# A change to a kernel

A Trainium2 kernel in raw Bass. Each change is traced through the code before it is run; then its result is given, and at the end why.

## The inputs

From the reference program:

~~~python
D_MODEL = 1024
BATCH = 1
SEQ = 512
DEPTH = 2
DEC_BATCH = 8
DEC_SEQ = 8
PAST_LEN = 4096
PAGE_SIZE = 128
D_MIX = D_MODEL
D_HALF = D_MIX // 2
LRU_HEADS = 8
LRU_HEAD_DIM = D_HALF // LRU_HEADS
LRU_CONV = 4
RG_C = 8.0
SC_CONV = 3
FFN_CONV = 3
D_FF = 2816
N_IN = 5 * D_HALF
EPS = 1e-6
kernel_name = "hybrid_rglru_shortconv_convffn_step"
_drawn_inputs = setup_inputs
def setup_inputs(seed: int = 0) -> dict:
    key = jax.random.key(seed)
    ks = iter(jax.random.split(key, 40))
    nrm = lambda shape, s: jax.random.normal(next(ks), shape, jnp.float32) * s
    d = {}
    d["x_prompt"] = nrm((BATCH, SEQ, D_MODEL), 1.0)
    d["x_sample"] = nrm((DEC_BATCH, DEC_SEQ, D_MODEL), 1.0)
    d["c_prompt"] = nrm((BATCH, D_MODEL), 1.0)
    d["c_sample"] = nrm((DEC_BATCH, D_MODEL), 1.0)
    d["state_lru_h"] = nrm((DEPTH, DEC_BATCH, D_HALF), 0.5)
    d["state_lru_conv"] = nrm((DEPTH, DEC_BATCH, LRU_CONV - 1, D_HALF), 0.5)
    d["state_sc_conv"] = nrm((DEPTH, DEC_BATCH, SC_CONV - 1, D_HALF), 0.5)
    d["state_ffn_conv"] = nrm((DEPTH, DEC_BATCH, FFN_CONV - 1, D_FF), 0.5)
    d["w_ada"] = nrm((DEPTH, D_MODEL, 6 * D_MODEL), 0.5 * D_MODEL ** -0.5)
    d["b_ada"] = nrm((DEPTH, 6 * D_MODEL), 0.01)
    d["norm1_g"] = 1.0 + nrm((DEPTH, D_MODEL), 0.01)
    d["norm2_g"] = 1.0 + nrm((DEPTH, D_MODEL), 0.01)
    d["w_in"] = nrm((DEPTH, D_MODEL, N_IN), D_MODEL ** -0.5)
    d["lru_conv_w"] = nrm((DEPTH, LRU_CONV, D_HALF), LRU_CONV ** -0.5)
    d["lru_conv_b"] = nrm((DEPTH, D_HALF), 0.01)
    d["lru_wa"] = nrm((DEPTH, LRU_HEADS, LRU_HEAD_DIM, LRU_HEAD_DIM), LRU_HEAD_DIM ** -0.5)
    d["lru_ba"] = nrm((DEPTH, D_HALF), 0.01)
    d["lru_wx"] = nrm((DEPTH, LRU_HEADS, LRU_HEAD_DIM, LRU_HEAD_DIM), LRU_HEAD_DIM ** -0.5)
    d["lru_bx"] = nrm((DEPTH, D_HALF), 0.01)
    u = jax.random.uniform(next(ks), (DEPTH, D_HALF), jnp.float32, 0.9, 0.999)
    a0 = u ** (1.0 / RG_C)
    d["lru_lambda"] = jnp.log(a0) - jnp.log1p(-a0)
    d["sc_conv_w"] = nrm((DEPTH, SC_CONV, D_HALF), SC_CONV ** -0.5)
    d["w_out"] = nrm((DEPTH, D_MIX, D_MODEL), D_MIX ** -0.5)
    d["ffn_w_up"] = nrm((DEPTH, D_MODEL, 2 * D_FF), D_MODEL ** -0.5)
    d["ffn_conv_w"] = nrm((DEPTH, FFN_CONV, D_FF), FFN_CONV ** -0.5)
    d["ffn_w_down"] = nrm((DEPTH, D_FF, D_MODEL), D_FF ** -0.5)
    d["final_g"] = 1.0 + nrm((D_MODEL,), 0.01)
    return d
def setup_inputs(seed=0):
    import zlib
    import numpy as np
    out = dict(_drawn_inputs(seed))
    spreads = {}
    factors = {'norm1_g': 3.772,
     'norm2_g': 26.719,
     'lru_ba': 43.319,
     'lru_bx': 30.467,
     'final_g': 31.062,
     'lru_conv_b': 4.554}
    for name, (base, spread) in spreads.items():
        noise = np.random.default_rng([zlib.crc32(name.encode()), seed]).standard_normal(out[name].shape)
        drawn = base * np.exp(spread * noise) if base else spread * noise
        out[name] = __import__('jax').numpy.asarray(drawn.astype(out[name].dtype))
    for name, factor in factors.items():
        out[name] = (out[name] * factor).astype(out[name].dtype)
    return out
~~~

## The kernel

This version passes the check below. Parts that the changes do not touch are left out, as marked.

~~~python
from contextlib import ExitStack
import concourse.bass as bass
from concourse import mybir
F32 = mybir.dt.float32
F32R = mybir.dt.float32r
ALU = mybir.AluOpType
ACT = mybir.ActivationFunctionType
P = 128
EPS = 1e-6
RG_C = 8.0
def hybrid_trunk_kernel(nc, a, o):
    L, D = a["w_ada"].shape[:2]
    SEQ = a["x_prompt"].shape[1]
    NB, TS = a["x_sample"].shape[:2]
    DH = a["lru_lambda"].shape[1]
    DFF = a["ffn_conv_w"].shape[2]
    HD = a["lru_wa"].shape[2]
    KX, KH, KF = D // P, DH // P, DFF // P
    HALF = (SEQ + NB * TS) // 2
    HP, HB = SEQ // 2, NB // 2
    HS = HALF - HP
    TOK = 2 * HALF
    PADS = 3
    SB0, SW = PADS + SEQ, PADS + TS
    PADW = SB0 + NB * SW
    NJ = 1 + NB
    GROUPS = [8, 8, KF - 16]
    NST_ = NB * TS
    assert (KX, KH, KF, HALF, NJ) == (8, 4, 22, 288, 9)
    V_BADA, V_N1, V_N2, V_CW, V_CB, V_BA, V_BX, V_LAM, V_SW = 0, 48, 56, 64, 80, 84, 88, 92, 96
    V_FW, V_SH, V_SLC, V_SSC, V_SF, V_SP, V_NSP, VN = 108, 174, 206, 302, 366, 718, 722, 726
    VT = [(0, 108, 4, 0), (1, 98, 4, 108), (2, 96, 4, 206), (3, 64, 4, 302),
          (4, 128, 5, 0), (5, 128, 5, 128), (6, 96, 5, 256)]
    N_LCS, N_SCS, N_HS, N_LCP, N_SCP, N_HP, N_FP, N_FS, NN = 0, 96, 160, 192, 204, 212, 216, 260, 612
    NST = [(0, 96), (96, 96), (192, 68), (260, 128), (388, 128), (516, 96)]
    NSO = [("lru_conv_s", 0, 0, 96, 0), ("sc_conv_s", 1, 0, 64, 0), ("lru_h_s", 1, 64, 32, 0),
# ... lines 37 to 39 left out
    T_CS, T_HS, T_BS, T_GL, T_WOUT = 4, 8, 12, 16, 20
    T_UP, T_DN = [28, 52, 76], [44, 68, 88]
    TL, PL = 96, 48
    MOD_SH1, MOD_G1, MOD_SH2, MOD_SC2, MOD_G2 = 0, 16, 24, 32, 40
    MOD_SC1 = 8
    with ExitStack() as ctx:
        def sb(name, shape, dt=F32):
            return ctx.enter_context(nc.sbuf_tensor(name, shape, dt))
        def sem(name):
            return ctx.enter_context(nc.semaphore(name))
        X = sb("X", [P, KX, 2, HALF])
        NH = sb("norm_hi", [P, KX, 2, HALF], F32R)
        NL = sb("norm_lo", [P, KX, 2, HALF], F32R)
        MH = sb("mid_hi", [P, 8, 2, HALF], F32R)
        ML = sb("mid_lo", [P, 8, 2, HALF], F32R)
        RAW = sb("w_raw", [P, 2, 8, 256])
        WH = sb("w_hi", [P, 2, 8, 256], F32R)
        WL = sb("w_lo", [P, 2, 8, 256], F32R)
        AW = sb("ada_w", [P, 2048])
        CT = sb("silu_c", [P, KX, 32])
        VEC = sb("vec", [P, L, VN])
        CUR = sb("vec_now", [P, VN])
        MOD = sb("mod", [P, 6 * KX, NJ])
        GS = sb("gain", [P, KX, NJ])
        BNEXT = sb("bias_next", [P, 16])
        ADS = sb("ada_rows", [P, 512])
        BLK = sb("gate_w", [P, 2, KH, P])
        IDN = sb("ident", [P, P])
        ONE = sb("ones", [P, P])
        AVG = sb("avg", [P, 1])
        EPST = sb("eps", [P, 1])
        STD = sb("std", [P, 6])
        RST = sb("rstd", [P, 6])
        NS = sb("new_states", [P, NN])
        SMALL = sb("small", [P, 160])
        XTMP = sb("x_tmp", [P, 2, NST_])
        WORK = sb("work", [P, 15 * PADW])
        def wk(i):
            return WORK[:, i * PADW:(i + 1) * PADW]
        CIN = [wk(0), wk(1)]
        XC = [wk(2 + c) for c in range(KH)]
        Z = [wk(6 + c) for c in range(KH)]
        TR, TI, TT = wk(10), wk(11), wk(12)
        HID = [wk(13), wk(14)]
        UC, GE = [wk(2), wk(3)], [wk(4), wk(5)]
        ACC = wk(14)[:, 0:TOK]
        SQ = [wk(11)[:, 0:TOK], wk(12)[:, 0:TOK]]
        SQ0 = [NS[:, 0:TOK], CUR[:, 0:TOK]]
        RSS = wk(4)[:, 0:TOK]
        T1 = [wk(3)[:, 0:TOK], wk(5)[:, 0:TOK]]
        DIAG = WORK[:, 13 * PADW:13 * PADW + 6 * P].rearrange("p (i n) -> p i n", i=6)
        NSR = WORK[:, 7 * PADW:7 * PADW + 6 * P].rearrange("p (i n) -> p i n", i=6)
        FGB = WORK[:, 0:D]
        XROW = WORK[:, 0:6 * D].rearrange("p (a n) -> p a n", a=6)
        VROW = WORK[:, 6 * D:6 * D + 15 * P].rearrange("p (a n) -> p a n", a=15)
        RAWF = [RAW[:, i].rearrange("p k n -> p (k n)") for i in range(2)]
        EARLY = [(AW[:], None), (RAWF[0], None), (RAWF[1], None), (WORK[:, 0:2048], None), (WORK[:, 2048:4096], None),
                 (WORK[:, 4096:6144], None), (AW[:], 0), (WORK[:, 0:2048], 3)]
        YROW = [RAW[:, i // 2].rearrange("p k n -> p (k n)")[:, (i % 2) * D:(i % 2 + 1) * D] for i in range(4)] \
            + [AW[:, 0:D], AW[:, D:2 * D]]
        PS = ctx.enter_context(nc.psum_tensor("ps", [P, 8, 512], F32))
        B_R, B_I, B_MISC, B_ADA = 4, 5, 6, 7
        def halves(t):
            return t[:, 0:TOK].rearrange("p (h n) -> p h n", h=2)
        def pr(t3):
            return t3[:, :, 0:HP]
        def sm(t3):
            return t3[:, :, HP:HALF].rearrange("p h (b t) -> p h b t", t=TS)
        def pp(t):
            return t[:, PADS:SB0].rearrange("p (h n) -> p h n", h=2)
        def spad(t):
            return t[:, SB0:PADW].rearrange("p (b n) -> p b n", b=NB)
        def sp4(t):
            return t[:, SB0:PADW].rearrange("p (h b n) -> p h b n", h=2, b=HB)[:, :, :, PADS:SW]
        def slot(s):
            return PS[:, 2 * s:2 * s + 2, 0:HALF]
        def perseq(v):
            return v.rearrange("p (h b u) -> p h b u", h=2, u=1).broadcast_to([P, 2, HB, TS])
        def token_tiles():
            return [(i, i // 2, (i % 2) * P, P) if i < 4 else (i, i - 4, HP, HS) for i in range(6)]
        tile_done = sem("tile_done")
        psum_free = [sem("psum_free0"), sem("psum_free1")]
        raw_full = [sem("raw_full0"), sem("raw_full1")]
        hi_done, lo_done = sem("hi_done"), sem("lo_done")
        ada_w_full, ada_slices = sem("ada_w_full"), sem("ada_slices")
        ada_rows_ready, ada_cols_done, mod_ready = sem("ada_rows_ready"), sem("ada_cols_done"), sem("mod_ready")
        blk_full, gate_done, gate_read, xc_ready = sem("blk_full"), sem("gate_done"), sem("gate_read"), sem("xc_ready")
# ... lines 127 to 130 left out
        x_ready, sq_ready, acc_ready = sem("x_ready"), sem("sq_ready"), sem("acc_ready")
        stat_done, std_ready, diag_ready, rs_done = sem("stat_done"), sem("std_ready"), sem("diag_ready"), sem("rs_done")
# ... lines 133 to 142 left out
        NVEC = 16
        block = ctx.enter_context(nc.Block())
        def done(l, t):
            return l * TL + t + 5
        def read(l, t):
            return l * (TL // 2) + t // 2 + 2
        def vectors(engine, l):
            def rows(name):
                return a[name][l].rearrange("(k p) -> k p", p=P)
# ... lines 152 to 181 left out
            def load(p, s, src):
                src = src.rearrange("o (k p) c -> p (o k) c", p=P)
                sp.wait_ge(lo_done, p + 1)
                sp.dma_start(RAW[:, s, 0:src.shape[1], :], src).then_inc(raw_full[s], 16)
# ... lines 186 to 230 left out
            def ada_load(n, l, r, k):
                chunk = l * KX + k
                pool.wait_ge(ada_slices, n + 1)
                pool.dma_start(AW[:], a["w_ada"].rearrange("l (k p) c -> (l k) p c", p=P)
                               [bass.ds(chunk, 1), :, r * 2048:(r + 1) * 2048]
                               .rearrange("o p c -> p (o c)")).then_inc(ada_w_full, 16)
# ... lines 237 to 256 left out
        def _(pe):
            T = nc.tensor
# ... lines 259 to 261 left out
            def chunk(i, s, k, xh, xl, start, stop):
                r, c = i // 2, (i % 2) * P
                for h in range(2):
                    out = PS[:, 2 * s + h, 0:HALF]
                    T.matmul(out, WH[:, r, k, c:c + P], xh[:, k, h, :], start=start, stop=False)
                    T.matmul(out, WH[:, r, k, c:c + P], xl[:, k, h, :], start=False, stop=False)
                    last = T.matmul(out, WL[:, r, k, c:c + P], xh[:, k, h, :], start=False, stop=stop)
                return last
            def tile(pair, i, xh, xl, order, ready=None):
                if i % 2 == 0:
                    pe.wait_ge(lo_done, pair + (i // 2 + 3))
                pe.wait_ge(psum_free[i % 2], pair + (i // 2 + 1))
                for j, k in enumerate(order):
                    if ready is not None:
                        pe.wait_ge(ready[0], ready[1] + (j + 1))
                    last = chunk(i, i % 2, k, xh, xl, j == 0, j == len(order) - 1)
                last.then_inc(tile_done, 1)
            def first_quad(pair, ready, rs):
                half = KX // 2
                for k, tiles in [(k, range(4)) for k in range(half)] + \
                        [(k, t) for t in ((0, 1), (2, 3)) for k in range(half, KX)]:
                    if 0 in tiles:
                        pe.wait_ge(norm_ready, ready + (k + 1))
                    for i in tiles:
                        if k == 0:
                            if i % 2 == 0:
                                pe.wait_ge(lo_done, pair + (i // 2 + 3))
                            if i < 2:
                                pe.wait_ge(psum_free[i], pair + 1)
                            if i == 3:
                                pe.wait_ge(rs_copied, rs)
                        last = chunk(i, i, k, NH, NL, k == 0, k == KX - 1)
                        if k == KX - 1:
                            last.then_inc(tile_done, 1)
            def ada_slice(n, k):
                src = EARLY[k][0] if n is None else AW
                if n is None:
                    pe.wait_ge(early_full[k], 16)
                else:
                    pe.wait_ge(ada_w_full, (n - KX) * 16 + 16)
                for g in range(4):
                    last = T.matmul(PS[32 * g:32 * g + 32, B_ADA, :], CT[:, k, :], src[:, g * 512:(g + 1) * 512],
                                    start=(k == 0), stop=(k == KX - 1))
                last.then_inc(ada_slices, 1)
            def ada_turn(m):
                pe.wait_ge(ada_rows_ready, m)
                for q in range(4):
                    last = T.transpose(PS[:, B_MISC, q * P:(q + 1) * P], ADS[:, q * P:(q + 1) * P], IDN[:])
                last.then_inc(ada_cols_done, 1)
            def norm_stats(m):
                pe.wait_ge(acc_ready, m)
                for i, h, t0, w in token_tiles():
                    last = T.matmul(PS[0:w, B_ADA, i:i + 1], ACC[:, h * HALF + t0:h * HALF + t0 + w], AVG[:],
                                    start=True, stop=True)
                last.then_inc(stat_done, 1)
            def norm_spread(m):
                pe.wait_ge(diag_ready, m)
                for i, h, t0, w in token_tiles():
                    last = T.matmul(PS[:, 6 + h, t0:t0 + w], ONE[0:w, :], DIAG[0:w, i, 0:w], start=True, stop=True)
                last.then_inc(rs_done, 1)
            pe.wait_ge(ident_ready, 4)
            pe.wait_ge(c_in, 32)
            T.transpose(PS[:, B_MISC, 0:72], VROW[0:72, 14, :], IDN[0:72, 0:72]).then_inc(c_cols, 1)
            pe.wait_ge(x_in, 48)
            for k in range(KX):
# ... lines 327 to 331 left out
            for l in range(L):
                pe.wait_ge(v_in[l], 16 * NVEC)
                if l:
                    pe.wait_ge(x_ready, KX // 2)
                for i, n, b, c in VT:
                    last = T.transpose(PS[:, b - 4 * l, c:c + n], VROW[0:n, 7 * l + i, :], IDN[0:n, 0:n])
                last.then_inc(v_cols, 1)
            norm_stats(1)
            pe.wait_ge(c_ready, 1)
            pe.wait_ge(std_ready, 1)
            for k in range(KX):
                ada_slice(None, k)
            ada_turn(1)
            with pe.Fori(0, L) as l:
                pe.wait_ge(mod_ready, l * 3 + 1)
                norm_spread(l * 2 + 1)
                first_quad(l * PL, l * 16, l * 2 + 1)
                for t in range(4, T_UP[0]):
                    if t < T_WOUT:
                        tile(l * PL + t // 4 * 2, t % 4, NH, NL, range(KX))
                    else:
                        tile(l * PL + t // 4 * 2, t % 4, MH, ML, [4, 5, 6, 7, 0, 1, 2, 3],
                             (mid_ready, l * 30) if t == T_WOUT else None)
                    if t in (12, 20):
                        if t == 12:
                            pe.wait_ge(gate_read, l * 8 + 4)
                        ada_turn(l * 3 + (2 if t == 12 else 3))
                    i, k = (t - 4) // 8, (t - 4) % 8
# ... lines 360 to 364 left out
                    if t in (9, 11, 13, 15):
# ... lines 366 to 373 left out
                        for m, b in ((0, B_R), (1, B_I)):
                            T.matmul(PS[:, b, :], BLK[:, m, c, :], XC[c][:, PADS:SB0], start=True, stop=True)
                            T.matmul(PS[:, B_MISC, m * NST_:(m + 1) * NST_], BLK[:, m, c, :],
                                     spad(XC[c])[:, :, PADS:SW], start=True, stop=True).then_inc(gate_done, 1)
                pe.wait_ge(ada_rows_ready, l * 3 + 4)
                norm_stats(l * 2 + 2)
                pe.wait_ge(mod_ready, l * 3 + 3)
                norm_spread(l * 2 + 2)
                first_quad(l * PL + T_UP[0] // 2, l * 16 + 8, l * 2 + 2)
                made = 8
                for g, K in enumerate(GROUPS):
# ... lines 385 to 393 left out
                    if g == 2:
                        pe.wait_ge(ns_ready, l + 1)
                        pe.wait_ge(mod_ready, l * 3 + 4)
                        for i, (c0, n) in enumerate(NST):
                            last = T.transpose(PS[0:n, B_MISC if i < 4 else B_R, (i % 4) * P:(i % 4 + 1) * P],
                                               NS[:, c0:c0 + n], IDN[:])
                        last.then_inc(ns_rows, 1)
                        for i in range(4):
                            tile(l * PL + T_DN[g] // 2 + 2, i, MH, ML, range(K))
                    made += K
                pe.wait_ge(ns_read, l * 6 + 6)
                norm_stats(l * 2 + 3)
            for i, h, t0, w in token_tiles():
                s = i % 3
                if i >= 3:
                    pe.wait_ge(y_rows, i - 2)
                for k in range(KX):
                    last = T.transpose(PS[0:w, 2 * s + k // 4, (k % 4) * P:(k % 4 + 1) * P], X[:, k, h, t0:t0 + w], IDN[:])
                last.then_inc(y_cols, 1)
        @block.scalar
        def _(act):
            A = nc.scalar.activation
            vectors(act, 0)
            def split(l, n, q=0):
                s = n % 2
                act.wait_ge(raw_full[s], l * (8 * PL) + q * 16 + 16 * (n // 2 + 1))
                act.wait_ge(tile_done, l * TL + q * 4 + (2 * n + 2))
                A(WH[:, s], RAW[:, s], ACT.Copy).then_inc(hi_done, 1)
            def ada_rows(m, first=False):
                act.wait_ge(ada_slices, m * 8 + 1)
                if not first:
                    act.wait_ge(ada_cols_done, m - 1)
                A(ADS[:], PS[:, B_ADA, :], ACT.Copy).then_inc(ada_rows_ready, 1)
            def std(m):
                act.wait_ge(stat_done, m)
                A(STD[:, 0:4], PS[:, B_ADA, 0:4], ACT.Sqrt, bias=EPST[:])
                A(STD[0:HS, 4:6], PS[0:HS, B_ADA, 4:6], ACT.Sqrt, bias=EPST[0:HS, :]).then_inc(std_ready, 1)
            def square(n, m):
                act.wait_ge(x_ready, n + (m + 1))
                A(halves(SQ[m % 2]), X[:, m], ACT.Square).then_inc(sq_ready, 1)
            def norm_round(m, n, sh):
                for k in range(KX):
                    act.wait_ge(t1_ready, n + (k + 1))
                    if k == 1:
                        A(halves(RSS), PS[:, 6:8, 0:HALF], ACT.Copy).then_inc(rs_copied, 1)
                    A(pr(NH[:, k]), pr(halves(T1[k % 2])), ACT.Identity, scale=GS[:, k, 0:1], bias=MOD[:, sh + k, 0:1])
                    act.wait_ge(norm_f, n + (k + 1))
                    A(NH[:, k, :, HP:HALF], halves(HID[k % 2])[:, :, HP:HALF], ACT.Copy).then_inc(norm_hi, 1)
# ... lines 442 to 467 left out
            with act.Fori(0, L) as l:
# ... lines 469 to 487 left out
                def gates(c):
                    if c:
                        act.wait_ge(scan_ready, l * 4 + c)
                    act.wait_ge(gate_done, l * 8 + (2 * c + 3))
                    for m, (row, b, v) in enumerate(((TR, B_R, V_BA), (TI, B_I, V_BX))):
                        bias = CUR[:, v + c:v + c + 1]
                        A(row[:, PADS:SB0], PS[:, b, :], ACT.Sigmoid, bias=bias)
                        A(spad(row)[:, :, PADS:SW], PS[:, B_MISC, m * NST_:(m + 1) * NST_].rearrange("p (b t) -> p b t", t=TS),
                          ACT.Sigmoid, bias=bias).then_inc(gate_read, 1)
                    act.wait_ge(gate_read, l * 8 + (2 * c + 2))
                    A(TT[:, PADS:], TR[:, PADS:], ACT.Tanh, scale=CUR[:, V_SP + c:V_SP + c + 1])
                    A(TR[:, PADS:], TR[:, PADS:], ACT.Exp, scale=CUR[:, V_NSP + c:V_NSP + c + 1]).then_inc(lru_act, 1)
                def root(c):
                    act.wait_ge(m2_ready, l * 4 + (c + 1))
                    A(TT[:, PADS:], TT[:, PADS:], ACT.Sqrt).then_inc(lru_act, 1)
                def sc_round(c):
                    act.wait_ge(psum_free[c % 2], read(l, T_BS + c))
                    A(MH[:, 4 + c], halves(HID[c % 2]), ACT.Copy).then_inc(prod_hi, 1)
# ... lines 506 to 533 left out
                split(l, 11)
                act.preload_act_table(ACT.Sqrt)
                for m in range(KX):
                    if m == 7:
                        ada_rows(l * 3 + 4)
                    square(l * 16 + 4, m)
                    if m in (1, 3, 5):
                        split(l, 12 + m // 2)
                std(l * 2 + 2)
                split(l, T_UP[0] // 2 + 1)
                act.preload_act_table(ACT.Gelu_apprx_tanh)
                norm_round(l * 2 + 2, l * 16 + 8, MOD_SH2)
# ... lines 546 to 561 left out
                for g, K in enumerate(GROUPS):
# ... lines 563 to 573 left out
                    else:
                        act.preload_act_table(ACT.Sqrt)
                        for m in range(KX):
                            square(l * 16 + 12, m)
                            if m in (1, 3):
                                split(l, nd + 2 + m // 2)
                            if m == 5:
# ... lines 581 to 583 left out
                                for i, (c0, n) in enumerate(NST):
                                    A(NSR[0:n, i, :], PS[0:n, B_MISC if i < 4 else B_R, (i % 4) * P:(i % 4 + 1) * P],
                                      ACT.Copy).then_inc(ns_read, 1)
                        std(l * 2 + 3)
                    made += K
        @block.vector
        def _(dve):
            V = nc.vector
            class Steps:
                base, n = 0, 0
                def __call__(self, ins):
                    ins.then_inc(dve_step, 1)
                    self.n += 1
                    dve.wait_ge(dve_step, self.base + self.n)
# ... lines 598 to 601 left out
            def split(l, n, q=0):
                s = n % 2
                dve.wait_ge(hi_done, l * PL + q * 2 + (n + 1))
                V.tensor_tensor(WL[:, s], RAW[:, s], WH[:, s].bitcast(F32), ALU.subtract).then_inc(lo_done, 1)
            def low(dst_lo, src, hi, signal):
                V.tensor_tensor(dst_lo, src, hi.bitcast(F32), ALU.subtract).then_inc(signal, 1)
            def product(row, g2, g4, src, signal):
                V.tensor_tensor(pr(halves(row)), g2, pr(src), ALU.mult)
                V.tensor_tensor(sm(halves(row)), g4, sm(src), ALU.mult).then_inc(signal, 1)
            def modulation(m, c0, bias):
                dve.wait_ge(ada_cols_done, m)
                out = MOD[:, c0:c0 + 16, :].rearrange("p (g q) j -> p g q j", g=4)
                src = PS[:, B_MISC, :].rearrange("p (q g j) -> p g q j", q=4, g=4)[:, :, :, 0:NJ]
                b = bias.rearrange("p (g q u) -> p g q u", g=4, u=1).broadcast_to([P, 4, 4, NJ])
                V.tensor_tensor(out, src, b, ALU.add).then_inc(mod_ready, 1)
            def gains(c0, v):
                step(V.tensor_scalar(GS[:], MOD[:, c0:c0 + KX, :], 1.0, None, ALU.add))
                g = CUR[:, v:v + KX].rearrange("p (k u) -> p k u", u=1).broadcast_to([P, KX, NJ])
                step(V.tensor_tensor(GS[:], GS[:], g, ALU.mult))
            def sum_square(n, m, sq=SQ):
                dve.wait_ge(sq_ready, n + (m + 1))
                if m == 0:
                    ins = V.tensor_copy(ACC, sq[0])
                else:
                    ins = V.tensor_tensor(ACC, ACC, sq[m % 2], ALU.add)
                if m < KX - 1:
                    step(ins)
                else:
                    ins.then_inc(acc_ready, 1)
            def rstd(m):
                dve.wait_ge(std_ready, m)
                step(V.reciprocal(RST[:], STD[:]))
            def diag(m):
                V.tensor_tensor(DIAG, IDN[:].rearrange("p (u n) -> p u n", u=1).broadcast_to([P, 6, P]),
                                RST[:].rearrange("p (i u) -> p i u", u=1).broadcast_to([P, 6, P]),
                                ALU.mult).then_inc(diag_ready, 1)
            def normalise(m, n, sh):
                def scaled(k):
                    rs = PS[:, 6:8, 0:HALF] if k < 2 else halves(RSS)
                    V.tensor_tensor(halves(T1[k % 2]), X[:, k], rs, ALU.mult).then_inc(t1_ready, 1)
                    dve.wait_ge(t1_ready, n + (k + 1))
                dve.wait_ge(rs_done, m)
                scaled(0)
                for k in range(KX):
                    f, t = halves(HID[k % 2]), halves(T1[k % 2])
                    V.tensor_tensor(sm(f), sm(t), perseq(GS[:, k, 1:NJ]), ALU.mult)
                    step(V.tensor_scalar(pr(f), pr(t), GS[:, k, 0:1], MOD[:, sh + k, 0:1], ALU.mult, ALU.add))
                    V.tensor_tensor(sm(f), sm(f), perseq(MOD[:, sh + k, 1:NJ]), ALU.add).then_inc(norm_f, 1)
                    if k < KX - 1:
                        if k == 1:
                            dve.wait_ge(rs_copied, m)
                        scaled(k + 1)
                    dve.wait_ge(norm_hi, n + (k + 1))
                    low(NL[:, k], halves(HID[k % 2]), NH[:, k], norm_ready)
            def residual(wait, s, xm, mod, free, signal=None):
                dve.wait_ge(tile_done, wait)
                V.scalar_tensor_tensor(out=pr(xm), in0=pr(slot(s)), scalar=mod(0, 1), in1=pr(xm),
                                       op0=ALU.mult, op1=ALU.add)
                tmp = XTMP[:, s].rearrange("p (h b t) -> p h b t", h=2, t=TS)
                V.tensor_tensor(tmp, sm(slot(s)), perseq(mod(1, NJ)), ALU.mult).then_inc(psum_free[s], 1)
                dve.wait_ge(psum_free[s], free)
                ins = V.tensor_tensor(sm(xm), sm(xm), tmp, ALU.add)
                if signal is None:
                    step(ins)
                else:
                    ins.then_inc(signal, 1)
            def conv3(out, row, w):
                step(V.tensor_scalar(out[:, PADS:], row[:, PADS:], w(2), None, ALU.mult))
                for k in range(2):
                    ins = V.scalar_tensor_tensor(out=out[:, PADS:], in0=row[:, k + 1:PADW - 2 + k], scalar=w(k),
                                                 in1=out[:, PADS:], op0=ALU.mult, op1=ALU.add)
                    if k == 0:
                        step(ins)
                return ins
# ... lines 676 to 681 left out
            for k in range(KX):
                if k % 2 == 0:
                    dve.wait_ge(x_cols, k + 1)
                    V.tensor_copy(X[:, k], slot(0)).then_inc(x_ready, 1)
                if k:
                    sum_square(0, k - 1, SQ0)
            sum_square(0, KX - 1, SQ0)
            dve.wait_ge(lam_e, 1)
            E, Zs, Z2, Q, M0 = (SMALL[:, c:c + 8] for c in (88, 96, 104, 112, 120))
            step(V.tensor_scalar(Q, E, 2.0, None, ALU.add))
# ... lines 692 to 701 left out
                step(V.scalar_tensor_tensor(out=m0, in0=q0, scalar=2.0, in1=m0, op0=ALU.mult, op1=ALU.add))
                step(V.tensor_scalar(VEC[:, l, V_SP:V_SP + 4], m0, RG_C, None, ALU.mult))
                step(V.tensor_scalar(VEC[:, l, V_NSP:V_NSP + 4], m0, -RG_C, None, ALU.mult))
            rstd(1)
            modulation(1, MOD_SH1, VEC[:, 0, 0:16])
            step(V.tensor_copy(CUR[:], VEC[:, 0, :]))
            dve.wait_ge(mod_ready, 1)
# ... lines 709 to 719 left out
            with dve.Fori(0, L) as l:
                step.base, step.n = l * DVE_STEPS + before, 0
                after = l * -1 + (L - 1)
                diag(l * 2 + 1)
                split(l, 1)
                normalise(l * 2 + 1, l * 16, MOD_SH1)
                slc = CUR[:, V_SLC:V_SLC + 96].rearrange("p (b k c) -> p b k c", k=3, c=KH)
# ... lines 727 to 753 left out
                def c_times_h(c):
                    s = c % 2
                    dve.wait_ge(psum_free[s], read(l, T_CS + c))
                    dve.wait_ge(tile_done, done(l, T_HS + c))
                    V.tensor_tensor(pp(Z[c]), pp(Z[c]), pr(slot(s)), ALU.mult)
                    V.tensor_tensor(sp4(Z[c]), sp4(Z[c]), sm(slot(s)), ALU.mult).then_inc(psum_free[s], 1)
                    dve.wait_ge(psum_free[s], read(l, T_HS + c))
                    V.tensor_copy(NS[:, N_SCP:N_SCP + 8].rearrange("p (k c) -> p k c", c=KH)[:, :, c], Z[c][:, SB0 - 2:SB0])
                    V.tensor_copy(NS[:, N_SCS:N_SCS + 64].rearrange("p (b k c) -> p b k c", k=2, c=KH)[:, :, :, c],
                                  spad(Z[c])[:, :, SW - 2:SW])
                def lru_m2(c):
                    dve.wait_ge(lru_act, l * 8 + (2 * c + 1))
                    step(V.tensor_tensor(CIN[1][:, PADS:], TR[:, PADS:], TR[:, PADS:], ALU.mult))
                    V.scalar_tensor_tensor(out=TT[:, PADS:], in0=CIN[1][:, PADS:], scalar=1.0, in1=TT[:, PADS:],
                                           op0=ALU.add, op1=ALU.mult).then_inc(m2_ready, 1)
                    step(V.tensor_tensor(TI[:, PADS:], TI[:, PADS:], XC[c][:, PADS:], ALU.mult))
# ... lines 770 to 782 left out
                def sc_product(c):
                    s = c % 2
                    step(conv3(CIN[0], Z[c], lambda k: CUR[:, V_SW + 4 * k + c:V_SW + 4 * k + c + 1]))
                    dve.wait_ge(tile_done, done(l, T_BS + c))
                    product(HID[s], pp(CIN[0]), sp4(CIN[0]), slot(s), psum_free[s])
                def sc_low(c):
                    dve.wait_ge(prod_hi, l * 30 + (c + 1))
                    low(ML[:, 4 + c], halves(HID[c % 2]), MH[:, 4 + c], mid_ready)
# ... lines 791 to 822 left out
                    dve.wait_ge(prod_hi, l * 30 + (c + 5))
                    low(ML[:, c], halves(HID[s]), MH[:, c], mid_ready)
                split(l, 11)
                for m in range(KX):
                    residual(done(l, T_WOUT + m), m % 2, X[:, m], lambda a_, b_, m=m: MOD[:, MOD_G1 + m, a_:b_],
                             read(l, T_WOUT + m), x_ready)
                    if m == 0:
                        modulation(l * 3 + 3, 32, CUR[:, 32:48])
                        dve.wait_ge(mod_ready, l * 3 + 3)
                        gains(MOD_SC2, V_N2)
                    else:
                        sum_square(l * 16 + 8, m - 1)
                    if m in (1, 3, 5):
                        split(l, 12 + m // 2)
                sum_square(l * 16 + 8, KX - 1)
                step(V.tensor_copy(BNEXT[:], VEC[:, bass.ds(after, 1), 0:16].rearrange("p o n -> p (o n)")))
                rstd(l * 2 + 2)
                diag(l * 2 + 2)
                split(l, T_UP[0] // 2 + 1)
                normalise(l * 2 + 2, l * 16 + 8, MOD_SH2)
                ssf = CUR[:, V_SF:V_SF + 352].rearrange("p (b k m) -> p b k m", k=2, m=KF)
# ... lines 844 to 867 left out
                for g, K in enumerate(GROUPS):
# ... lines 869 to 895 left out
                    else:
# ... lines 897 to 899 left out
                        step(V.tensor_copy(CUR[:], VEC[:, bass.ds(after, 1), :].rearrange("p o n -> p (o n)")))
                        dve.wait_ge(mod_ready, l * 3 + 4)
                        gains(MOD_SC1, V_N1)
                        for m in range(KX):
                            residual(done(l, T_DN[g] + m), m % 2, X[:, m], lambda a_, b_, m=m: MOD[:, MOD_G2 + m, a_:b_],
                                     read(l, T_DN[g] + m), x_ready)
                            if m:
                                sum_square(l * 16 + 16, m - 1)
                            if m in (1, 3):
                                split(l, nd + 2 + m // 2)
                            if m == 5:
                                split(l, PL)
                        sum_square(l * 16 + 16, KX - 1)
                        rstd(l * 2 + 3)
                    made += K
                assert step.n == DVE_STEPS, step.n
            step.base, step.n = L * DVE_STEPS + before, 0
            dve.wait_ge(fg_in, 16)
            for i, h, t0, w in token_tiles():
                s = i % 3
                dve.wait_ge(y_cols, i + 1)
                V.scalar_tensor_tensor(out=YROW[i][0:w].rearrange("p (b n) -> p b n", b=2), in0=PS[0:w, 2 * s:2 * s + 2, :],
                                       scalar=RST[0:w, i:i + 1], in1=FGB[0:w].rearrange("p (b n) -> p b n", b=2),
                                       op0=ALU.mult, op1=ALU.mult).then_inc(y_rows, 1)
UP_STEPS = 6
DVE_STEPS = 180
_OUT = ["y_prompt", "y_sample", "new_lru_h_p", "new_lru_conv_p", "new_sc_conv_p", "new_ffn_conv_p",
        "new_lru_h_s", "new_lru_conv_s", "new_sc_conv_s", "new_ffn_conv_s"]
_INS = ["x_prompt", "x_sample", "c_prompt", "c_sample", "state_lru_h", "state_lru_conv", "state_sc_conv",
# ... lines 929 to 931 left out
def kernel(**inputs):
# ... lines 933 to 937 left out
    for name in _INS:
        arrays["in_" + name] = x = np.ascontiguousarray(inputs[name])
        a[name] = nc.dram_tensor("in_" + name, x.shape, mybir.dt.from_np(x.dtype), kind="ExternalInput").ap()
    L, DB, _, DH = inputs["state_lru_conv"].shape
    DFF = inputs["state_ffn_conv"].shape[3]
# ... lines 943 to 945 left out
    for name, shape in zip(_OUT, shapes):
        o[name] = nc.dram_tensor("out_" + name, tuple(shape), F32, kind="ExternalOutput").ap()
# ... lines 948 to 951 left out
~~~

## The check

Each version is built for the chip and then run in the instruction-level simulator with its race detector on. The run must end, and the outputs must be finite and agree with the reference within bounds. A version can fail by a data race, a semaphore race, a deadlock, NaN or inf, wrong values, a read of memory that it has not written, or a refusal by the build. The simulator fills memory that was never written with NaN and refuses most reads of bytes that still belong to an earlier tile.

## Change 1, to the kernel above

~~~diff
--- before.py
+++ after.py
@@ -117,7 +117,12 @@
             return v.rearrange("p (h b u) -> p h b u", h=2, u=1).broadcast_to([P, 2, HB, TS])
         def token_tiles():
             return [(i, i // 2, (i % 2) * P, P) if i < 4 else (i, i - 4, HP, HS) for i in range(6)]
+        def half_tiles(h):
+            return [(t0, w, 3 * h + t0 // P) for _, hh, t0, w in token_tiles() if hh == h]
+        def stat_bank(h):
+            return PS[:, B_ADA if h else B_I, 400:406]
         tile_done = sem("tile_done")
+        half_done = sem("half_done")
         psum_free = [sem("psum_free0"), sem("psum_free1")]
         raw_full = [sem("raw_full0"), sem("raw_full1")]
         hi_done, lo_done = sem("hi_done"), sem("lo_done")
@@ -276,6 +281,16 @@
                         pe.wait_ge(ready[0], ready[1] + (j + 1))
                     last = chunk(i, i % 2, k, xh, xl, j == 0, j == len(order) - 1)
                 last.then_inc(tile_done, 1)
+            def last_tile(pair, order):
+                pe.wait_ge(psum_free[1], pair + 2)
+                for h in range(2):
+                    out = PS[:, 2 + h, 0:HALF]
+                    for j, k in enumerate(order):
+                        hi, lo = WH[:, 1, k, P:2 * P], WL[:, 1, k, P:2 * P]
+                        T.matmul(out, hi, MH[:, k, h, :], start=(j == 0), stop=False)
+                        T.matmul(out, hi, ML[:, k, h, :], start=False, stop=False)
+                        last = T.matmul(out, lo, MH[:, k, h, :], start=False, stop=(j == len(order) - 1))
+                    last.then_inc(tile_done if h else half_done, 1)
             def first_quad(pair, ready, rs):
                 half = KX // 2
                 for k, tiles in [(k, range(4)) for k in range(half)] + \
@@ -308,16 +323,16 @@
                 for q in range(4):
                     last = T.transpose(PS[:, B_MISC, q * P:(q + 1) * P], ADS[:, q * P:(q + 1) * P], IDN[:])
                 last.then_inc(ada_cols_done, 1)
-            def norm_stats(m):
-                pe.wait_ge(acc_ready, m)
-                for i, h, t0, w in token_tiles():
-                    last = T.matmul(PS[0:w, B_ADA, i:i + 1], ACC[:, h * HALF + t0:h * HALF + t0 + w], AVG[:],
+            def norm_stats(m, h):
+                pe.wait_ge(acc_ready, m * 2 + (h - 1))
+                for t0, w, c in half_tiles(h):
+                    last = T.matmul(stat_bank(h)[0:w, c:c + 1], ACC[:, h * HALF + t0:h * HALF + t0 + w], AVG[:],
                                     start=True, stop=True)
                 last.then_inc(stat_done, 1)
-            def norm_spread(m):
-                pe.wait_ge(diag_ready, m)
-                for i, h, t0, w in token_tiles():
-                    last = T.matmul(PS[:, 6 + h, t0:t0 + w], ONE[0:w, :], DIAG[0:w, i, 0:w], start=True, stop=True)
+            def norm_spread(m, h):
+                pe.wait_ge(diag_ready, m * 2 + (h - 1))
+                for t0, w, c in half_tiles(h):
+                    last = T.matmul(PS[:, 6 + h, t0:t0 + w], ONE[0:w, :], DIAG[0:w, c, 0:w], start=True, stop=True)
                 last.then_inc(rs_done, 1)
             pe.wait_ge(ident_ready, 4)
             pe.wait_ge(c_in, 32)
@@ -336,19 +351,23 @@
                 for i, n, b, c in VT:
                     last = T.transpose(PS[:, b - 4 * l, c:c + n], VROW[0:n, 7 * l + i, :], IDN[0:n, 0:n])
                 last.then_inc(v_cols, 1)
-            norm_stats(1)
+            for h in range(2):
+                norm_stats(1, h)
             pe.wait_ge(c_ready, 1)
-            pe.wait_ge(std_ready, 1)
+            pe.wait_ge(std_ready, 2)
             for k in range(KX):
                 ada_slice(None, k)
             ada_turn(1)
             with pe.Fori(0, L) as l:
                 pe.wait_ge(mod_ready, l * 3 + 1)
-                norm_spread(l * 2 + 1)
+                for h in range(2):
+                    norm_spread(l * 2 + 1, h)
                 first_quad(l * PL, l * 16, l * 2 + 1)
                 for t in range(4, T_UP[0]):
                     if t < T_WOUT:
                         tile(l * PL + t // 4 * 2, t % 4, NH, NL, range(KX))
+                    elif t == T_UP[0] - 1:
+                        last_tile(l * PL + t // 4 * 2, range(KX))
                     else:
                         tile(l * PL + t // 4 * 2, t % 4, MH, ML, [4, 5, 6, 7, 0, 1, 2, 3],
                              (mid_ready, l * 30) if t == T_WOUT else None)
@@ -375,10 +394,13 @@
                             T.matmul(PS[:, b, :], BLK[:, m, c, :], XC[c][:, PADS:SB0], start=True, stop=True)
                             T.matmul(PS[:, B_MISC, m * NST_:(m + 1) * NST_], BLK[:, m, c, :],
                                      spad(XC[c])[:, :, PADS:SW], start=True, stop=True).then_inc(gate_done, 1)
+                pe.wait_ge(gate_read, l * 8 + 8)
+                norm_stats(l * 2 + 2, 0)
                 pe.wait_ge(ada_rows_ready, l * 3 + 4)
-                norm_stats(l * 2 + 2)
+                norm_stats(l * 2 + 2, 1)
                 pe.wait_ge(mod_ready, l * 3 + 3)
-                norm_spread(l * 2 + 2)
+                for h in range(2):
+                    norm_spread(l * 2 + 2, h)
                 first_quad(l * PL + T_UP[0] // 2, l * 16 + 8, l * 2 + 2)
                 made = 8
                 for g, K in enumerate(GROUPS):
@@ -398,13 +420,17 @@
                             last = T.transpose(PS[0:n, B_MISC if i < 4 else B_R, (i % 4) * P:(i % 4 + 1) * P],
                                                NS[:, c0:c0 + n], IDN[:])
                         last.then_inc(ns_rows, 1)
-                        for i in range(4):
+                        for i in range(3):
                             tile(l * PL + T_DN[g] // 2 + 2, i, MH, ML, range(K))
+                        last_tile(l * PL + T_DN[g] // 2 + 2, range(K))
                     made += K
                 pe.wait_ge(ns_read, l * 6 + 6)
-                norm_stats(l * 2 + 3)
+                for h in range(2):
+                    norm_stats(l * 2 + 3, h)
             for i, h, t0, w in token_tiles():
                 s = i % 3
+                if i == 2:
+                    pe.wait_ge(std_ready, 2 * (2 * L + 1))
                 if i >= 3:
                     pe.wait_ge(y_rows, i - 2)
                 for k in range(KX):
@@ -425,12 +451,18 @@
                     act.wait_ge(ada_cols_done, m - 1)
                 A(ADS[:], PS[:, B_ADA, :], ACT.Copy).then_inc(ada_rows_ready, 1)
             def std(m):
-                act.wait_ge(stat_done, m)
-                A(STD[:, 0:4], PS[:, B_ADA, 0:4], ACT.Sqrt, bias=EPST[:])
-                A(STD[0:HS, 4:6], PS[0:HS, B_ADA, 4:6], ACT.Sqrt, bias=EPST[0:HS, :]).then_inc(std_ready, 1)
+                for h in range(2):
+                    act.wait_ge(stat_done, m * 2 + (h - 1))
+                    A(STD[:, 3 * h:3 * h + 2], stat_bank(h)[:, 3 * h:3 * h + 2], ACT.Sqrt, bias=EPST[:])
+                    A(STD[0:HS, 3 * h + 2:3 * h + 3], stat_bank(h)[0:HS, 3 * h + 2:3 * h + 3], ACT.Sqrt,
+                      bias=EPST[0:HS, :]).then_inc(std_ready, 1)
             def square(n, m):
                 act.wait_ge(x_ready, n + (m + 1))
-                A(halves(SQ[m % 2]), X[:, m], ACT.Square).then_inc(sq_ready, 1)
+                if m < KX - 1:
+                    A(halves(SQ[m % 2]), X[:, m], ACT.Square).then_inc(sq_ready, 1)
+                else:
+                    h = m - (KX - 1)
+                    A(halves(SQ[1])[:, h], X[:, KX - 1, h], ACT.Square).then_inc(sq_ready, 1)
             def norm_round(m, n, sh):
                 for k in range(KX):
                     act.wait_ge(t1_ready, n + (k + 1))
@@ -534,11 +566,11 @@
                 split(l, 11)
                 act.preload_act_table(ACT.Sqrt)
                 for m in range(KX):
-                    if m == 7:
-                        ada_rows(l * 3 + 4)
-                    square(l * 16 + 4, m)
+                    square(l * 18 + 4, m)
                     if m in (1, 3, 5):
                         split(l, 12 + m // 2)
+                square(l * 18 + 4, KX)
+                ada_rows(l * 3 + 4)
                 std(l * 2 + 2)
                 split(l, T_UP[0] // 2 + 1)
                 act.preload_act_table(ACT.Gelu_apprx_tanh)
@@ -574,7 +606,7 @@
                     else:
                         act.preload_act_table(ACT.Sqrt)
                         for m in range(KX):
-                            square(l * 16 + 12, m)
+                            square(l * 18 + 13, m)
                             if m in (1, 3):
                                 split(l, nd + 2 + m // 2)
                             if m == 5:
@@ -584,6 +616,7 @@
                                 for i, (c0, n) in enumerate(NST):
                                     A(NSR[0:n, i, :], PS[0:n, B_MISC if i < 4 else B_R, (i % 4) * P:(i % 4 + 1) * P],
                                       ACT.Copy).then_inc(ns_read, 1)
+                        square(l * 18 + 13, KX)
                         std(l * 2 + 3)
                     made += K
         @block.vector
@@ -624,23 +657,24 @@
                     ins = V.tensor_copy(ACC, sq[0])
                 else:
                     ins = V.tensor_tensor(ACC, ACC, sq[m % 2], ALU.add)
-                if m < KX - 1:
-                    step(ins)
-                else:
-                    ins.then_inc(acc_ready, 1)
-            def rstd(m):
-                dve.wait_ge(std_ready, m)
-                step(V.reciprocal(RST[:], STD[:]))
-            def diag(m):
-                V.tensor_tensor(DIAG, IDN[:].rearrange("p (u n) -> p u n", u=1).broadcast_to([P, 6, P]),
-                                RST[:].rearrange("p (i u) -> p i u", u=1).broadcast_to([P, 6, P]),
+                step(ins)
+            def sum_half(n, h, sq=SQ):
+                dve.wait_ge(sq_ready, n)
+                acc = halves(ACC)[:, h]
+                V.tensor_tensor(acc, acc, halves(sq[1])[:, h], ALU.add).then_inc(acc_ready, 1)
+            def rstd(m, h):
+                c = 3 * h
+                dve.wait_ge(std_ready, m * 2 + (h - 1))
+                step(V.reciprocal(RST[:, c:c + 3], STD[:, c:c + 3]))
+                V.tensor_tensor(DIAG[:, c:c + 3], IDN[:].rearrange("p (u n) -> p u n", u=1).broadcast_to([P, 3, P]),
+                                RST[:, c:c + 3].rearrange("p (i u) -> p i u", u=1).broadcast_to([P, 3, P]),
                                 ALU.mult).then_inc(diag_ready, 1)
             def normalise(m, n, sh):
                 def scaled(k):
                     rs = PS[:, 6:8, 0:HALF] if k < 2 else halves(RSS)
                     V.tensor_tensor(halves(T1[k % 2]), X[:, k], rs, ALU.mult).then_inc(t1_ready, 1)
                     dve.wait_ge(t1_ready, n + (k + 1))
-                dve.wait_ge(rs_done, m)
+                dve.wait_ge(rs_done, m * 2)
                 scaled(0)
                 for k in range(KX):
                     f, t = halves(HID[k % 2]), halves(T1[k % 2])
@@ -665,6 +699,28 @@
                     step(ins)
                 else:
                     ins.then_inc(signal, 1)
+            def last_residual(h, ready, c, free):
+                dve.wait_ge(*ready)
+                x = X[:, KX - 1, h]
+                V.scalar_tensor_tensor(out=x[:, 0:HP], in0=PS[:, 2 + h, 0:HP], scalar=MOD[:, c, 0:1], in1=x[:, 0:HP],
+                                       op0=ALU.mult, op1=ALU.add)
+                tmp = XTMP[:, 1].rearrange("p (h b t) -> p h b t", h=2, t=TS)[:, h]
+                gate = MOD[:, c, 1 + h * HB:1 + (h + 1) * HB].rearrange("p (b u) -> p b u", u=1).broadcast_to([P, HB, TS])
+                ins = V.tensor_tensor(tmp, PS[:, 2 + h, HP:HALF].rearrange("p (b t) -> p b t", t=TS), gate, ALU.mult)
+                if h == 0:
+                    step(ins)
+                else:
+                    ins.then_inc(psum_free[1], 1)
+                    dve.wait_ge(psum_free[1], free)
+                xs = x[:, HP:HALF].rearrange("p (b t) -> p b t", t=TS)
+                V.tensor_tensor(xs, xs, tmp, ALU.add).then_inc(x_ready, 1)
+            def residual_and_norm(l, n, t, c, m):
+                last_residual(0, (half_done, m - 1), c, None)
+                sum_square(n, KX - 2)
+                sum_half(n + KX, 0)
+                last_residual(1, (tile_done, done(l, t)), c, read(l, t))
+                sum_half(n + (KX + 1), 1)
+                rstd(m, 0)
             def conv3(out, row, w):
                 step(V.tensor_scalar(out[:, PADS:], row[:, PADS:], w(2), None, ALU.mult))
                 for k in range(2):
@@ -685,7 +741,8 @@
                     V.tensor_copy(X[:, k], slot(0)).then_inc(x_ready, 1)
                 if k:
                     sum_square(0, k - 1, SQ0)
-            sum_square(0, KX - 1, SQ0)
+            for h in range(2):
+                sum_half(KX, h, SQ0)
             dve.wait_ge(lam_e, 1)
             E, Zs, Z2, Q, M0 = (SMALL[:, c:c + 8] for c in (88, 96, 104, 112, 120))
             step(V.tensor_scalar(Q, E, 2.0, None, ALU.add))
@@ -702,7 +759,8 @@
                 step(V.scalar_tensor_tensor(out=m0, in0=q0, scalar=2.0, in1=m0, op0=ALU.mult, op1=ALU.add))
                 step(V.tensor_scalar(VEC[:, l, V_SP:V_SP + 4], m0, RG_C, None, ALU.mult))
                 step(V.tensor_scalar(VEC[:, l, V_NSP:V_NSP + 4], m0, -RG_C, None, ALU.mult))
-            rstd(1)
+            rstd(1, 0)
+            rstd(1, 1)
             modulation(1, MOD_SH1, VEC[:, 0, 0:16])
             step(V.tensor_copy(CUR[:], VEC[:, 0, :]))
             dve.wait_ge(mod_ready, 1)
@@ -720,7 +778,6 @@
             with dve.Fori(0, L) as l:
                 step.base, step.n = l * DVE_STEPS + before, 0
                 after = l * -1 + (L - 1)
-                diag(l * 2 + 1)
                 split(l, 1)
                 normalise(l * 2 + 1, l * 16, MOD_SH1)
                 slc = CUR[:, V_SLC:V_SLC + 96].rearrange("p (b k c) -> p b k c", k=3, c=KH)
@@ -823,7 +880,7 @@
                     dve.wait_ge(prod_hi, l * 30 + (c + 5))
                     low(ML[:, c], halves(HID[s]), MH[:, c], mid_ready)
                 split(l, 11)
-                for m in range(KX):
+                for m in range(KX - 1):
                     residual(done(l, T_WOUT + m), m % 2, X[:, m], lambda a_, b_, m=m: MOD[:, MOD_G1 + m, a_:b_],
                              read(l, T_WOUT + m), x_ready)
                     if m == 0:
@@ -831,13 +888,12 @@
                         dve.wait_ge(mod_ready, l * 3 + 3)
                         gains(MOD_SC2, V_N2)
                     else:
-                        sum_square(l * 16 + 8, m - 1)
+                        sum_square(l * 18 + 8, m - 1)
                     if m in (1, 3, 5):
                         split(l, 12 + m // 2)
-                sum_square(l * 16 + 8, KX - 1)
+                residual_and_norm(l, l * 18 + 8, T_WOUT + KX - 1, MOD_G1 + KX - 1, l * 2 + 2)
                 step(V.tensor_copy(BNEXT[:], VEC[:, bass.ds(after, 1), 0:16].rearrange("p o n -> p (o n)")))
-                rstd(l * 2 + 2)
-                diag(l * 2 + 2)
+                rstd(l * 2 + 2, 1)
                 split(l, T_UP[0] // 2 + 1)
                 normalise(l * 2 + 2, l * 16 + 8, MOD_SH2)
                 ssf = CUR[:, V_SF:V_SF + 352].rearrange("p (b k m) -> p b k m", k=2, m=KF)
@@ -900,17 +956,17 @@
                         step(V.tensor_copy(CUR[:], VEC[:, bass.ds(after, 1), :].rearrange("p o n -> p (o n)")))
                         dve.wait_ge(mod_ready, l * 3 + 4)
                         gains(MOD_SC1, V_N1)
-                        for m in range(KX):
+                        for m in range(KX - 1):
                             residual(done(l, T_DN[g] + m), m % 2, X[:, m], lambda a_, b_, m=m: MOD[:, MOD_G2 + m, a_:b_],
                                      read(l, T_DN[g] + m), x_ready)
                             if m:
-                                sum_square(l * 16 + 16, m - 1)
+                                sum_square(l * 18 + 17, m - 1)
                             if m in (1, 3):
                                 split(l, nd + 2 + m // 2)
                             if m == 5:
                                 split(l, PL)
-                        sum_square(l * 16 + 16, KX - 1)
-                        rstd(l * 2 + 3)
+                        residual_and_norm(l, l * 18 + 17, T_DN[g] + KX - 1, MOD_G2 + KX - 1, l * 2 + 3)
+                        rstd(l * 2 + 3, 1)
                     made += K
                 assert step.n == DVE_STEPS, step.n
             step.base, step.n = L * DVE_STEPS + before, 0
@@ -919,10 +975,10 @@
                 s = i % 3
                 dve.wait_ge(y_cols, i + 1)
                 V.scalar_tensor_tensor(out=YROW[i][0:w].rearrange("p (b n) -> p b n", b=2), in0=PS[0:w, 2 * s:2 * s + 2, :],
-                                       scalar=RST[0:w, i:i + 1], in1=FGB[0:w].rearrange("p (b n) -> p b n", b=2),
+                                       scalar=RST[0:w, 3 * h + t0 // P:3 * h + t0 // P + 1], in1=FGB[0:w].rearrange("p (b n) -> p b n", b=2),
                                        op0=ALU.mult, op1=ALU.mult).then_inc(y_rows, 1)
 UP_STEPS = 6
-DVE_STEPS = 180
+DVE_STEPS = 184
 _OUT = ["y_prompt", "y_sample", "new_lru_h_p", "new_lru_conv_p", "new_sc_conv_p", "new_ffn_conv_p",
         "new_lru_h_s", "new_lru_conv_s", "new_sc_conv_s", "new_ffn_conv_s"]
 _INS = ["x_prompt", "x_sample", "c_prompt", "c_sample", "state_lru_h", "state_lru_conv", "state_sc_conv",
~~~

### Trace

1. Hunks in order.
 - Helpers: `half_tiles` (column 3h + t0//128), `stat_bank` (bank 5 for h=0, bank 7 for h=1, columns 400:406), new semaphore `half_done`.
 - PE: `last_tile` finishes bank 2, then bank 3. `norm_stats`/`norm_spread` work per half, and `stat_done`, `diag_ready`, `rs_done`, `acc_ready` count 2 per norm.
 - PE calls: start, loop, new waits on `gate_read`, and on `std_ready` before y tile 2.
 - ACT: `std` per half, `square` index 7 split into 7 and 8, `x_ready` base `l*18`, `ada_rows(l*3+4)` moved after the squares.
 - DVE: `sum_half`, `rstd` merged with the diagonal, `last_residual`, `residual_and_norm`, loops to KX-1.
 - Output scale column, and `DVE_STEPS` 184.

2. Columns. h=0 gives t0 0, 128, 256 in columns 0, 1, 2 with widths 128, 128, 32; h=1 gives 3, 4, 5. `std` writes 3h, 3h+1 full and 3h+2 on HS=32 rows. The spread uses `DIAG[0:w, c, 0:w]`, and the output scalar is `3 * h + t0 // P`. All name the same column.
 Rows 32 to 127 of STD column 2 are read by `reciprocal(RST[:, c:c+3], ...)`, while formerly the partial columns were 4 and 5. The initial fill of STD is left out, so no fault is shown.

3. Is `last_tile` the same product? Old i=3: r=1, c=128, slot 1, `psum_free[1] >= pair+2`; the new code uses `WH[:, 1, k, P:2*P]`, banks 2 and 3, the same wait. The `lo_done` wait belonged to even i and is met by tile 2. For t=27 the pair is l*48+12; for the down tile T_DN[2]=88 the K is 6. Each half opens its own bank with `start=(j == 0)`, so neither clears the other's bits. `half_done` rises on PE's bank 2 while PE goes on into bank 3; DVE reads bank 2 only. No bank is shared, and the Trainium skill states that matmuls complete in program order.

4. `half_done` values: the wait is m-1, i.e. 1, 2 for l=0 and 3, 4 for l=1, against two increments per layer. `tile_done` still gets one per tile. `psum_free[1]` still gets one, at h=1 only, with `read(0,27)` = 15 unchanged. The h=0 read of bank 2 is covered by that later `psum_free[1]` increment at h=1; `step(ins)` only orders `tmp` within DVE.

5. `x_ready`: initial 4 (even k), then per norm 7+2=9. `square(4, m)` waits 5 to 11 for m=0..6, 12 for m=7, 13 for m=8. The second norm has base 13, ending at 22; l=1 has base 22. `sq_ready` starts at 8 with KX initial squares: base 8, `sum_half` waits 16 and 17; second base 17, waits 25 and 26; l=1 base 26. These agree.

6. Is SQ[1] overwritten early by square 7? Its last reader is `sum_square(n, 5)`, stepped in trip m=6 before `last_residual(0)` raises `x_ready`. Square 8 uses the other half. `sum_square(n, 6)` is stepped before `sum_half`, so ACC is current.

7. Step total. Old norm: 7 stepped sums and 1 reciprocal = 8. New: 6 in the loop, `last_residual(0)` 1, sum 6 1, two reciprocals 2 = 10. Two norms add 4, so 180 becomes 184. The prologue gains one step; the line defining `before` is left out.

8. Does the earlier DIAG write touch live data? PADW = 515 + 88 = 603; DIAG starts at 7839, ACC at 8442. `DIAG[:, 0:3]` ends at 8223, clear of ACC, so half-0 diagonal is safe. `DIAG[:, 3:6]` covers 8223 to 8607, overlapping ACC columns 0 to 164, all in half 0. That half was read by `norm_stats(m, 0)`, and `rstd(m, 1)` waits for `std_ready` 2m, after both `stat_done` values. Closed.
 At the start, VROW reaches 8064, so DIAG overlaps VROW 13 and 14. Both are transposed by PE before `norm_stats(1, h)`, and `std_ready` follows that. SQ[0], SQ[1], RSS and FGB lie below 7839.

9. Bank 5 within the loop. The gates read `PS[:, B_I, :]`; four c give 8 `gate_read` per layer, and PE waits `l * 8 + 8` before `norm_stats(l*2+2, 0)`. ACT's queue is strict FIFO, so the B_I read precedes the last increment. State transposes use banks 6 and 4 only. Then `first_quad` tile 2 writes banks 4 and 5, but behind `norm_ready`, downstream of `diag_ready` and hence of `std`.

10. Bank 7. `ada_rows` reads it whole; `norm_stats(..., 1)` waits `ada_rows_ready, l*3+4`. Does moving that copy deadlock? ACT needs square 8, hence `x_ready` 13, hence `last_residual(1)`, hence `tile_done` from `last_tile`, issued earlier on PE. `norm_stats(...,0)` needs only square 7. `ada_rows` precedes `std`, and PE's half-0 statistic does not depend on the copy. No cycle. Spread h=1 writes bank 7 after `rstd(m,1)`, so after the ACT read. Early ada slices wait `std_ready, 2`.

11. Second norm and end. PE waits `ns_read`, then statistics wait `acc_ready` 2m-1 and 2m. Both norms order `std` half 0 after the ACT squares, and `rstd(m,0)` after `sum_half(...,1)`, so DVE never blocks what ACT needs. Transposes of X follow `acc_ready` 10, after the last X write. Tile 2 enters banks 4, 5 after `std_ready` 2*(5)=10, matching five norms with two increments. Without that wait ACT's bank 5 read could collide; the line is present.

12. Bank 5 at the start. VT for l=0 puts transposes in bank 5, columns 0 to 351. `norm_stats(1, 0)` writes columns 400 to 402 there, gated by `acc_ready` 1. Could the copy of those transposes still be reading? The Trainium skill says a same-bank, same-quadrant access collides at any address. The copies that follow `v_cols` are left out, so whether they precede `sq_ready` or `acc_ready` is not shown. The data itself is not overwritten.

13. New operands: PSUM slices of 256 and 32 columns in fp32, gate broadcast [P,4,8] against 32 columns viewed as 4×8, one PSUM input per DVE instruction. `XTMP[:, 1]` half views match. In `last_residual`, the read of `tmp` follows `step` or the `psum_free` wait. Legal.

14. Weighing. All printed counters, steps and overlaps agree. The riskiest new access in printed code is the half-1 DIAG write over ACC, closed by `dve.wait_ge(std_ready, m * 2 + (h - 1))`. The remaining exposure is bank 5 in the prologue and the STD fill, both dependent on lines left out. The forecast is a pass, with a PSUM bank conflict in the prologue as the main alternative.

Verdict before the run: it passes the check (chance of passing: 71 in 100).

### Result

The version passed the check.

## Why change 1 passed

A near version failed with a data race:

~~~text
PsumBankConflict: PSUM bank conflict (core 0): PE WRITE(ps) and the earlier Activation READ(ps) both use PSUM bank 5, partitions 0-31, and nothing orders them: the earlier instruction is Activation instruction #562 and engine PE is only synchronized with Activation instructions through #560.
Prior Instruction I-5253 : ACT Activation out=[dt.float32@std_set+2:[[6, 32], [1, 1]]] in=[dt.float32@ps_set+2962:[[4096, 32], [1, 1]], dt.float32@eps_set:[[1, 32], [1, 1]], 1, 0] func=ActivationFunctionType.Sqrt  update:S[std_ready]++1
[cut]
~~~

From that version to this one:

~~~diff
--- before.py
+++ after.py
@@ -430,4 +430,6 @@
             for i, h, t0, w in token_tiles():
                 s = i % 3
+                if i == 2:
+                    pe.wait_ge(std_ready, 2 * (2 * L + 1))
                 if i >= 3:
                     pe.wait_ge(y_rows, i - 2)
~~~

The near version breaks in the final output phase. `stat_bank` puts the half-0 statistics in bank 5 (`B_I`). The y transposes use `2 * s + k // 4`, so tile `i == 2` writes banks 4 and 5.

PE reaches tile 2 after its last `norm_stats`. Its waits there cover `acc_ready`, not ACT's Sqrt reads of bank 5. The line that orders them is `pe.wait_ge(std_ready, 2 * (2 * L + 1))`. With L = 2 that is 10: five norms, two increments each, so every Sqrt is complete.

The near version lacks only that line. Its message names an ACT Sqrt reading `ps` at offset 2962 = 5 × 512 + 400 + 2, on 32 partitions. That is `stat_bank(0)[0:HS, 2:3]`, instruction #562. PE was synchronized only through #560, likely the last half square. The PE write is not named; likely it is a tile 2 transpose with k of 4 or more.

The deciding rule is that two engines on one bank and quadrant must be ordered: the message names the bank and the partitions, and the PSUM page adds that a different address still collides. The kernel before the change kept the statistics in bank 7, which the y tiles never touch.

The trace in hindsight. The forecast was right. Step 11 decided it: tile 2 enters banks 4 and 5 only after `std_ready` reaches 10, and it said that without the wait ACT's bank 5 read could collide, which the near run shows. Step 14 ranked the DIAG write over ACC as riskiest; that one is closed too, by the `std_ready` wait in `rstd`. Two doubts rested on left-out lines: the first fill of STD in step 2 and the prologue copies out of bank 5 in step 12. The pass settles both for the simulator; on a chip they are not run. Step 7 left `before` unseen, and the pass leaves no fault there.

To carry over. When a small result moves to another PSUM bank, list every later writer of that bank, including those after the loop, and find for each the wait that covers the last read by the other engine, not merely the input of the producing matmul.
